# A change to a kernel

A Trainium2 kernel in Tile for eight cores. Each change is traced through the code before it is run; then its result is given, and at the end why.

## The inputs

From the reference program:

~~~python
D_MODEL = 1024
BATCH = 1
SEQ = 512
DEPTH = 2
CHUNK = 64
Q_BLOCK = 128
EPS = 1e-6
SSD_HEAD_DIM = 64
SSD_WIDTH = D_MODEL // 2
SSD_HEADS = SSD_WIDTH // SSD_HEAD_DIM
SSD_GROUPS = 2
SSD_STATE = 64
CONV_WIDTH = 4
XBC_WIDTH = SSD_WIDTH + 2 * SSD_GROUPS * SSD_STATE
POOL_WINDOWS = (2, 4, 8, 16)
POOL_GROUPS = len(POOL_WINDOWS)
POOL_WIDTH = D_MODEL // 4
POOL_GROUP_DIM = POOL_WIDTH // POOL_GROUPS
SB_HEAD_DIM = 64
SB_WIDTH = D_MODEL // 4
SB_HEADS = SB_WIDTH // SB_HEAD_DIM
MIX_WIDTH = SSD_WIDTH + POOL_WIDTH + SB_WIDTH
IN_WIDTH = SSD_WIDTH + XBC_WIDTH + SSD_HEADS + POOL_WIDTH + 3 * SB_WIDTH
PEER_HEADS = 8
PEER_TOPK = 16
N_KEYS = 128
N_EXPERTS = N_KEYS * N_KEYS
PEER_QDIM = 256
PEER_HALF = PEER_QDIM // 2
PEER_BLOCK = 128
kernel_name = "hybrid_ssd_pool_stickbreak_peer"
_drawn_inputs = setup_float32
def setup_float32(seed: int = 0):
    key = jax.random.key(0)
    ks = jax.random.split(key, 22)
    L, D = DEPTH, D_MODEL
    f32 = jnp.float32
    nrm = jax.random.normal
    dt0 = jnp.exp(jax.random.uniform(ks[9], (L, SSD_HEADS), f32,
                                     float(np.log(1e-3)), float(np.log(1e-1))))
    return {
        'x': nrm(ks[0], (BATCH, SEQ, D), f32),
        'c': nrm(ks[1], (BATCH, D), f32),
        'ada_w': nrm(ks[2], (L, D, 6 * D), f32) * (0.5 * D ** -0.5),
        'ada_b': nrm(ks[3], (L, 6 * D), f32) * 0.01,
        'mix_norm_g': 1.0 + 0.05 * nrm(ks[4], (L, D), f32),
        'ffn_norm_g': 1.0 + 0.05 * nrm(ks[5], (L, D), f32),
        'w_in': nrm(ks[6], (L, D, IN_WIDTH), f32) * D ** -0.5,
        'conv_w': nrm(ks[7], (L, CONV_WIDTH, XBC_WIDTH), f32) * CONV_WIDTH ** -0.5,
        'conv_b': nrm(ks[8], (L, XBC_WIDTH), f32) * 0.01,
        'dt_bias': dt0 + jnp.log(-jnp.expm1(-dt0)),
        'a_log': jnp.log(jax.random.uniform(ks[10], (L, SSD_HEADS), f32, 1.0, 16.0)),
        'd_skip': 1.0 + 0.05 * nrm(ks[11], (L, SSD_HEADS), f32),
        'ssd_norm_g': 1.0 + 0.05 * nrm(ks[12], (L, SSD_WIDTH), f32),
        'pool_w': nrm(ks[13], (L, POOL_GROUPS, POOL_GROUP_DIM, POOL_GROUP_DIM), f32) * POOL_GROUP_DIM ** -0.5,
        'pool_scale': 1.0 + 0.1 * nrm(ks[14], (L, POOL_WIDTH), f32),
        'w_out': nrm(ks[15], (L, MIX_WIDTH, D), f32) * MIX_WIDTH ** -0.5,
        'peer_wq': nrm(ks[16], (L, D, PEER_HEADS * PEER_QDIM), f32) * D ** -0.5,
        'peer_keys': nrm(ks[17], (L, PEER_HEADS, 2, N_KEYS, PEER_HALF), f32) * PEER_HALF ** -0.5,
        'peer_u': nrm(ks[18], (L, N_EXPERTS, D), f32) * D ** -0.5,
        'peer_v': nrm(ks[19], (L, N_EXPERTS, D), f32),
        'final_norm_g': 1.0 + 0.05 * nrm(ks[20], (D,), f32),
    }
def setup_float32(seed=0):
    import zlib
    import numpy as np
    out = dict(_drawn_inputs(seed))
    spreads = {}
    factors = {'conv_b': 3.489}
    for name, (base, spread) in spreads.items():
        noise = np.random.default_rng([zlib.crc32(name.encode()), seed]).standard_normal(out[name].shape)
        drawn = base * np.exp(spread * noise) if base else spread * noise
        out[name] = jnp.asarray(drawn.astype(out[name].dtype))
    for name, factor in factors.items():
        out[name] = (out[name] * factor).astype(out[name].dtype)
    return out
def setup_inputs():
    return {k: jnp.asarray(v).astype(jnp.bfloat16) for k, v in setup_float32(0).items()}
~~~

## The kernel

This version passes the check below. Parts that the changes do not touch are left out, as marked.

~~~python
import ml_dtypes
import numpy as np
from concourse import bass, mybir
BF = mybir.dt.bfloat16
F32 = mybir.dt.float32
F16 = mybir.dt.float16
I32 = mybir.dt.int32
AF = mybir.ActivationFunctionType
ALU = mybir.AluOpType
AX = mybir.AxisListType
RG = [list(range(8))]
ALL = ("core_a", "core_b", "hbm")
EPS = 1e-6
NL = 2
WC = 482
def input_shard_spec():
    return {
# ... lines 18 to 21 left out
        "dt_bias": (None, ALL),
        "a_log": (None, ALL),
        "d_skip": (None, ALL),
# ... lines 25 to 27 left out
        "peer_keys": (None, ALL, None, None, None),
        "peer_u": (None, ALL, None),
        "peer_v": (None, ALL, None),
    }
def _consts():
    k = np.arange(128)[:, None]
    m = np.arange(128)[None, :]
    ident = (k == m).astype(np.float32)
    maskneg = np.where(k < m, 0.0, -30000.0)
    mask01 = np.where(k < m, 1.0, 0.0)
# ... lines 38 to 49 stand in the diff
            for tp in range(128):
                for t in range(tp, min(tp + w, 144)):
                    cnt = min(t + 1, w) if kind == 0 else w
                    pool[g, tp, kind, t] = 1.0 / cnt
                pool[g, tp, kind, tp] -= 1.0
    return bfc, fc, pool.reshape(4, 128, 288).astype(ml_dtypes.bfloat16)
def kernel(tc, ins, outs, dbg=None):
    nc = tc.nc
    V, A, P, T, S = nc.vector, nc.scalar, nc.gpsimd, nc.tensor, nc.sync
    ET = mybir.EngineType
    out = outs[0]
    bfc, fc, poolc = _consts()
    bfc_d = nc.inline_tensor(bfc, name="cst_hf")
    fc_d = nc.inline_tensor(fc, name="cst_f32")
# ... lines 64 to 69 left out
    def a2a(o, i, stream=None):
        coll(o, i, "rearrange", "R p S f -> S p R f", stream)
    def ag(o, i):
        coll(o, i, "repeat", "R p f -> S p R f")
    from contextlib import ExitStack
    with ExitStack() as es:
        es.enter_context(tc.manual_schedule(engines={ET.PE, ET.Activation, ET.DVE, ET.Pool, ET.SP}))
        cp = es.enter_context(tc.sbuf_pool(name="cst", bufs=1))
        wp = es.enter_context(tc.sbuf_pool(name="wts", bufs=1))
        up = es.enter_context(tc.sbuf_pool(name="ust", bufs=6))
        sp = es.enter_context(tc.sbuf_pool(name="act", bufs=1))
        s2 = es.enter_context(tc.sbuf_pool(name="act2", bufs=2))
        pp = es.enter_context(tc.psum_pool(name="ps", bufs=8))
        def bank(shape, dt=F32, name="b"):
            return pp.tile(shape, dt, name=name, tag="b")
        c_col = cp.tile([128, 1], BF, name="c_col")
        S.dma_start(out=c_col[:], in_=ins["c"][:, :].rearrange("o p -> p o"))
        ada0 = wp.tile([128, 8456], BF, name="ada0", tag="g16")
# ... lines 88 to 94 stand in the diff
        win_raw = [ada0[:, 6144:8456]]
        S.dma_start(out=win_raw[0][:, 0:1280], in_=ins["w_in"][0, :, 0:1280])
        S.dma_start(out=win_raw[0][:, 1280:2312], in_=ins["w_in"][0, :, 1280:2312])
        st1 = cp.tile([40, 128], BF, name="st1")
        S.dma_start(out=st1[0:16, :], in_=ins["mix_norm_g"][:, :].rearrange("l (k p) -> (l k) p", p=128))
        S.dma_start(out=st1[16:32, :], in_=ins["ffn_norm_g"][:, :].rearrange("l (k p) -> (l k) p", p=128))
        S.dma_start(out=st1[32:40, :], in_=ins["final_norm_g"][:].rearrange("(k p) -> k p", p=128))
        UT = wp.tile([128, 8, 2048], BF, name="UT")
# ... lines 103 to 117 stand in the diff
        V.memset(cs2[:], 0.0)
        cw = ins["conv_w"][:, :, :].rearrange("l k c -> (l k) c")
        cbias = ins["conv_b"]
        S.dma_start(out=cs1[0:8, 0:64], in_=cw[:, bass.ds(pid * 64, 64)])
        S.dma_start(out=cs1[8:10, 0:64], in_=cbias[:, bass.ds(pid * 64, 64)])
        S.dma_start(out=cs1[0:8, 64:128], in_=cw[:, bass.ds((pid // 4) * 64 + 512, 64)])
        S.dma_start(out=cs1[8:10, 64:128], in_=cbias[:, bass.ds((pid // 4) * 64 + 512, 64)])
        S.dma_start(out=cs2[0:8, 64:128], in_=cw[:, bass.ds((pid // 4) * 64 + 640, 64)])
# ... lines 126 to 136 stand in the diff
        S.dma_start(out=pw[:], in_=ins["pool_w"][:, 0, :, :].rearrange("l c d -> c l d"))
        st3 = cp.tile([16, 64], BF, name="st3")
        S.dma_start(out=st3[:], in_=ins["ssd_norm_g"][:, :].rearrange("l (k p) -> (l k) p", p=64))
# ... lines 140 to 157 stand in the diff
                if j >= 16:
                    return
                ntr[l] += 1
                un = ust.pop((l, j))
                pu = bank([128, 8, 128], BF)
                for k in range(8):
                    T.transpose(pu[:, k, :], un[:, 128 * k : 128 * k + 128], identb[:])
                dst = UT[:, :, 128 * j : 128 * j + 128]
                if e == "V":
                    V.tensor_copy(dst, pu[:])
                else:
                    A.copy(dst, pu[:])
        vts = [None, None]
        nv = [0, 0]
        def v_alloc(l):
            vts[l] = wp.tile([128, 16, 1024], BF, name=f"vt{l}", tag="vt")
        def v_load(l, n=1):
            if vts[l] is None:
                return
            for _ in range(n):
# ... lines 178 to 181 left out
                S.dma_start(out=vts[l][:, j, :], in_=ins["peer_v"][l, 128 * j : 128 * j + 128, :])
        wo = [None, None]
        wq = [None, None]
        def load_wo(l):
            t = wo[l] = wp.tile([128, 8, 1024], BF, name=f"wo{l}", tag="wo")
            gate(t[0:1, 0, 0:1])
            src = ins["w_out"]
            for c in range(0, 8, 2):
                S.dma_start(out=t[0:64, c : c + 2, :], in_=src[l, 64 * c : 64 * c + 128, :].rearrange("(c p) d -> p c d", p=64))
            for c in range(0, 8, 4):
                S.dma_start(out=t[64:96, c : c + 4, :], in_=src[l, 512 + 32 * c : 640 + 32 * c, :].rearrange("(c p) d -> p c d", p=32))
                S.dma_start(out=t[96:128, c : c + 4, :], in_=src[l, 768 + 32 * c : 896 + 32 * c, :].rearrange("(c p) d -> p c d", p=32))
        def load_wq(l):
# ... lines 195 to 231 stand in the diff
        xT = cp.tile([128, 8, 64], F32, name="xT")
        sq = sp.tile([128, 8, 64], F16, name="sq")
        A.activation(sq[:], px[:], AF.Square)
        V.tensor_copy(xT[:], px[:])
        psn0 = bank([128, 64])
        for k in range(8):
            T.matmul(psn0[:], lhsT=onesb, rhs=sq[:, k, :], start=(k == 0), stop=(k == 7))
        def bcn(a, n=8):
            return a.unsqueeze(2).to_broadcast([128, n, 64])
        def rstd(psn):
            sd = sp.tile([128, 64], F32, name="sd")
            A.activation(sd[:], psn[:], AF.Sqrt, scale=1.0 / 1024, bias=epst[:])
            rs = sp.tile([128, 64], F32, name="rs")
            V.reciprocal(rs[:], sd[:])
            return rs
        xa = sp.tile([128, 8, 64], F32, name="xa")
# ... lines 248 to 256 stand in the diff
            r = win_raw[l]
            ws = (sp if tag == "act" else wp).tile([128, 8, WC], BF, name="ws", tag=tag)
            for (o, n, src, rep), e in zip(SEGS, engs):
                if rep == 1:
                    d, s_ = ws[:, :, o : o + n], r[:, src : src + 8 * n].rearrange("p (s n) -> p s n", n=n)
                else:
                    d = ws[:, :, o : o + n].rearrange("p (s b) n -> p s b n", b=rep)
                    s_ = r[:, src : src + (8 // rep) * n].rearrange("p (s n) -> p s n", n=n).unsqueeze(2).to_broadcast([128, 8 // rep, rep, n])
                if e == "V":
                    V.tensor_copy(d, s_)
                elif e == "A":
                    A.copy(d, s_)
                else:
                    P.tensor_copy(d, s_)
# ... lines 271 to 276 stand in the diff
        V.tensor_copy(gv[:], pg[:])
        AB = {}
        def ab(l, w, gcol, shs, scs):
            a = cp.tile([128, 8], F32, name=f"A{l}{w}")
            V.scalar_tensor_tensor(a[:], mod[:, l, scs : scs + 8], 1.0, gv[:, gcol : gcol + 8], op0=ALU.add, op1=ALU.mult)
            AB[l, w] = (a, mod[:, l, shs : shs + 8])
        mod_fin(rva, modf[:, 0:16], slice(0, 16), 16)
        ab(0, 0, 0, 0, 8)
        def norm_gather(l, w, psn, first=False):
            sh = AB[l, w][1]
            rs = None if first else rstd(psn)
            hbs = [sp.tile([128, 4, 64], F16, name=f"hb{h}") for h in range(2)]
            hfs = [sp.tile([128, 4, 8, 64], F16, name=f"hf{h}") for h in range(2)]
# ... lines 290 to 297 stand in the diff
            with tc.collective(replica_groups=RG, shared_outs=[hfs[0][:], hfs[1][:]], sems=2) as cc:
                incs = [cc.remote_dma_broadcast_einops(hfs[h][:], hbs[h][:], remote_sem=cc.sems[h], repeat="R p k t -> S p k R t") for h in range(2)]
                for h in range(2):
                    cc.wait_inc(cc.sems[h], incs[h], acquire=[hfs[h][:]])
            return [hfs[k // 4][:, k % 4].rearrange("p r t -> p (r t)") for k in range(8)]
        hk = norm_gather(0, 0, None, True)
        gate(ada0[0:1, 2048:2049])
        for o in range(2048, 6144, 1024):
            S.dma_start(out=ada0[:, o : o + 1024], in_=ins["ada_w"][0, :, o : o + 1024])
        u_load(0, 4)
        load_wo(0)
        load_wq(0)
        pc = bank([128, 2, 10], BF)
        T.transpose(pc[:, 0, :], cs1[:], identb[0:10, 0:10])
        T.transpose(pc[:, 1, :], cs2[:], identb[0:10, 0:10])
        cv = cp.tile([128, 2, 10], F32, name="cv")
# ... lines 314 to 319 stand in the diff
                for j in range(4):
# ... lines 321 to 330 stand in the diff
        A.activation(aneg[:], hdf[:, 1, :], AF.Exp)
        V.tensor_scalar_mul(aneg[:], aneg[:], -1.0)
        dsk = cp.tile([64, NL, 64], F16, name="dsk")
        for l in range(NL):
# ... lines 335 to 341 stand in the diff
        rw = cp.tile([128, 2, 515], F16, name="rw")
        P.memset(rw[:, :, 0:3], 0.0)
        def mixer(l, hk, dg, mid, post):
            w = wl[l]
            wd = [512 - 128 * i for i in range(4)]
            def pj(ps, lo, hi, k0, k1):
                for k in range(k0, k1):
                    T.matmul(ps[:], lhsT=w[:, k, lo:hi], rhs=hk[k], start=(k == 0), stop=(k == 7), skip_group_check=True)
            psq, p1, p2 = bank([128, 512]), bank([128, 512]), bank([128, 512])
# ... lines 351 to 354 left out
            qs = sp.tile([64, 512], F16, name="qs")
            ks = sp.tile([64, 512], F16, name="ks")
            V.tensor_scalar_mul(qs[:], psq[0:64, :], 0.125)
            A.copy(ks[:], psq[64:128, :])
            pt = bank([128, 4, 97])
            for t in range(4):
                for k in range(8):
                    T.matmul(pt[:, t, :], lhsT=hk[k][:, 128 * t : 128 * t + 128], rhs=w[:, k, 384:481], start=(k == 0), stop=(k == 7))
            dt = sp.tile([128, 4], F32, name="dt")
            A.activation(dt[:], pt[:, :, 96], AF.Softplus, bias=hdf[:, 0, l : l + 1])
            xpv = sp.tile([128, 4, 96], F16, name="xpv")
            V.tensor_copy(xpv[:], pt[:, :, 0:96])
# ... lines 367 to 374 stand in the diff
            SPt, W = SW[:, 0], SW[:, 1]
            D, M = SW[:, 2], SW[:, 3]
            zs = []
            for i in range(4):
                z = bank([128, wd[i]])
                T.matmul(z[:], lhsT=ks[:, 128 * i : 128 * i + 128], rhs=qs[:, 128 * i : 512], start=True, stop=False, skip_group_check=True)
                A.activation(SPt[:, i, 0 : wd[i]], z[:], AF.Softplus)
# ... lines 382 to 395 stand in the diff
            for t in range(4):
# ... lines 397 to 442 stand in the diff
            for i in range(4):
                T.matmul(py[:, 128 * i : 512], lhsT=xdt[:, i, :], rhs=M[:, i, 0 : wd[i]], start=False, stop=(i == 3), skip_group_check=True)
            V.tensor_mul(ysend[0:64, :], py[:], a2[0:64, :])
            yr = s2.tile([128, 8, 64], F16, name="yr")
            a2a(yr[:], ysend[:].rearrange("p (s t) -> p s t", s=8))
            if dbg:
                dbg(f"ysend{l}", ysend[:])
            post()
            return yr
        def resid(ps, l, gs, m0, m1, a):
            for m in range(m0, m1):
                V.scalar_tensor_tensor(xT[:, m, :], ps[:, m - m0, :], mod[:, l, gs + m : gs + m + 1], xT[:, m, :], op0=ALU.mult, op1=ALU.add)
            A.activation(sq[:, m0:m1], xT[:, m0:m1], AF.Square)
            if isinstance(a, tuple):
                xa_part(AB[a][0], m0, m1)
            else:
                P.tensor_mul(xh[:, m0:m1], xT[:, m0:m1], bcn(a[:, m0:m1], m1 - m0))
        pf = []
        def ones_mm(psn, m0, m1, last=False):
            for k in range(m0, m1):
                if last:
                    if not pf:
                        pf.extend(bank([64, 4, 128], F16) for _ in range(2))
                    T.transpose(pf[k // 4][:, k % 4, :], xh[:, k, :], ident)
                    T.matmul(psn[:], lhsT=sq[:, k, :], rhs=onesb[:, 0:1], start=(k == 0), stop=(k == 7), skip_group_check=True)
                else:
                    T.matmul(psn[:], lhsT=onesb, rhs=sq[:, k, :], start=(k == 0), stop=(k == 7))
        def mix_out(l, yr, mid, a):
            ysq = sp.tile([64, 8, 64], F16, name="ysq")
            V.tensor_mul(ysq[:], yr[0:64], yr[0:64])
            yg = sp.tile([64, 8, 64], F32, name="yg", tag="yg")
            P.tensor_mul(yg[:], yr[0:64], ssg[:, 8 * l : 8 * l + 8].unsqueeze(2).to_broadcast([64, 8, 64]))
            pn = bank([64, 2, 64])
            for g in range(2):
                for j in range(4):
                    T.matmul(pn[:, g, :], lhsT=onesb[0:64, 0:64], rhs=ysq[:, 4 * g + j, :], start=(j == 0), stop=(j == 3))
            sg = sp.tile([64, 2, 64], F32, name="sg")
            A.activation(sg[:], pn[:], AF.Sqrt, scale=1.0 / 256, bias=epst[0:64])
            rg = sp.tile([64, 2, 64], F32, name="rg")
            V.reciprocal(rg[:], sg[:])
            for g in range(2):
                V.tensor_mul(yr[0:64, 4 * g : 4 * g + 4], yg[:, 4 * g : 4 * g + 4], rg[:, g, :].unsqueeze(1).to_broadcast([64, 4, 64]))
            mid()
            psn = bank([128, 64])
            for q in range(4):
                pw_ = bank([128, 2, 64])
                for m in range(2):
                    for c in range(8):
                        T.matmul(pw_[:, m, :], lhsT=wo[l][:, c, 256 * q + 128 * m : 256 * q + 128 * m + 128], rhs=yr[:, c, :], start=(c == 0), stop=(c == 7))
                resid(pw_[:], l, 16, 2 * q, 2 * q + 2, a)
                if q:
                    ones_mm(psn, 2 * q - 2, 2 * q)
            ones_mm(psn, 6, 8)
            return psn
        RECT = [(0, 1, 16, 0), (1, 2, 8, 16), (2, 4, 5, 24), (4, 8, 3, 34), (8, 16, 1, 46)]
        NCAND = 54
        def ffn(l, hk, vt, a_next, early, vpre, vend):
# ... lines 500 to 545 left out
            code = sp.tile([128, 4, NCAND], I32, name="code")
# ... lines 547 to 555 left out
            V.tensor_sub(cand[:], cand[:], mx[:].unsqueeze(2).to_broadcast([128, 4, NCAND]))
            V.scalar_tensor_tensor(cand[:].bitcast(I32), cand[:].bitcast(I32), -16384, code[:], op0=ALU.bitwise_and, op1=ALU.bitwise_or)
            sel = sp.tile([128, 4, 16], F32, name="sel")
            for t in range(4):
                V.max(sel[:, t, 0:8], cand[:, t, :])
                scr2 = s2.tile([128, NCAND], F32, name="scr2")
                V.match_replace(scr2[:], sel[:, t, 0:8], cand[:, t, :], -3.0e38)
                V.max(sel[:, t, 8:16], scr2[:])
            vals = sp.tile([128, 4, 3, 16], F16, name="vals")
            si = sel[:].bitcast(I32)
            ii = sp.tile([128, 4, 2, 16], I32, name="ii")
            ge = sp.tile([128, 4, 16], F32, name="ge")
            A.activation(ge[:], sel[:], AF.Exp)
# ... lines 569 to 575 left out
            V.tensor_reduce(gs[:], ge[:], axis=AX.X, op=ALU.add)
            V.reciprocal(gs[:], gs[:])
            V.tensor_mul(vals[:, :, 2, :], ge[:], gs[:].unsqueeze(2).to_broadcast([128, 4, 16]))
            pv = bank([48, 4, 128], F16)
            for t in range(4):
                T.transpose(pv[:, t, :], vals[:, t].rearrange("p q e -> p (q e)"), ident)
            vs = sp.tile([48, 512], F16, name="vs", tag="pooled")
            V.tensor_copy(vs[:], pv[:].rearrange("p t c -> p (t c)"))
            kv = s2.tile([128, 3, 64], F16, name="kv")
            with tc.collective(replica_groups=RG, shared_outs=[kv[:]], sems=1) as cc:
                (r,) = cc.sems
                n = 0
                for q in range(3):
                    n += cc.remote_dma_broadcast_einops(kv[:, q, :], vs[16 * q : 16 * q + 16, :], remote_sem=r, rearrange="R e (S t) -> S (R e) t")
                cc.wait_inc(r, n, acquire=[kv[:]])
            U(8)
            U(9)
            Gs = wp.tile([128, 4, 8, 16, 16], F16, name="Gs", tag="wo")
            Gr = wp.tile([128, 4, 8, 16, 16], F16, name="Gr", tag="g16")
# ... lines 595 to 601 stand in the diff
                def kb(q):
                    return kv[:, q, 8 * c : 8 * c + 8].unsqueeze(1).to_broadcast([128, 128, 8])
                V.tensor_tensor(oa[:], iota8[:], kb(0), op=ALU.is_equal)
                V.tensor_mul(oa[:], oa[:], kb(2))
                V.tensor_tensor(ob_[:], iota8[:], kb(1), op=ALU.is_equal)
                for h in range(2):
                    pg_ = bank([128, 4, 128])
                    for tt in range(4):
                        t = 4 * h + tt
                        T.matmul(pg_[:, tt, :], lhsT=ob_[:, :, t], rhs=oa[:, :, t], start=True, stop=True)
                    t0 = 8 * (c % 2) + 4 * h
                    A.copy(Gs[:, c // 2, :, :, t0 : t0 + 4].rearrange("p s i t -> p t (s i)"), pg_[:])
# ... lines 614 to 616 left out
                for j in UAFTER[c]:
# ... lines 618 to 627 left out
            sqrt_table()
            vpre()
            last = not isinstance(a_next, tuple)
            psn = bank([64, 1] if last else [128, 64], name="psn")
            def piece(m0, m1):
                n = m1 - m0
                os_ = s2.tile([128, 8, 2, 64], F16, name="os_")
                orv = s2.tile([128, 8, 2, 64], F16, name="orv")
                for m in range(m0, m1):
                    pm = bank([128, 512])
                    for j in range(16):
                        T.matmul(pm[:], lhsT=vt[:, j, 128 * m : 128 * m + 128], rhs=act[:, j, :], start=(j == 0), stop=(j == 15))
                    A.copy(os_[:, :, m - m0, :], pm[:].rearrange("p (s t) -> p s t", s=8))
                ov, rv = os_[:].rearrange("p s m t -> p s (m t)"), orv[:].rearrange("p s m t -> p s (m t)")
                a2a(rv[:, :, 0 : 64 * n], ov[:, :, 0 : 64 * n])
                def red():
                    pr = bank([128, 2, 64])
                    for r in range(8):
                        T.matmul(pr[:, 0:n, :], lhsT=ident, rhs=orv[:, r, 0:n, :], start=(r == 0), stop=(r == 7))
                    resid(pr[:, 0:n, :], l, 40, m0, m1, a_next)
                return red, (m0, m1)
            prev = None
            pones = []
            for m0, m1 in ((0, 2), (2, 4), (4, 6), (6, 7), (7, 8)):
                cur = piece(m0, m1)
                for o in pones:
                    ones_mm(psn, *o, last)
                pones = []
                if prev:
                    prev[0]()
                    pones.append(prev[1])
                prev = cur
            vend()
            for o in pones:
                ones_mm(psn, *o, last)
            prev[0]()
            ones_mm(psn, *prev[1], last)
            return psn
        def nop(j=0):
# ... lines 667 to 677 stand in the diff
            for o in range(0, 6144, 1024):
                S.dma_start(out=adl1[:, o : o + 1024], in_=ins["ada_w"][1, :, o : o + 1024])
            win_raw.append(adl1[:, 6144:8456])
# ... lines 681 to 694 stand in the diff
        v_alloc(0)
        gate(vts[0][0:1, 0, 0:1])
# ... lines 697 to 709 stand in the diff
            ab(1, 0, 8, 0, 8)
            ab(1, 1, 24, 24, 32)
            dgl.append(mk_dg(1))
            u_load(1, 6)
            load_wo(1)
        def vend0():
            v_alloc(1)
            fill(1, "AVA")
        psn = ffn(0, hk, vts[0], (1, 0), early0, vpre0, vend0)
        if dbg:
            dbg("xT1", xT[:].rearrange("p k t -> p (k t)"))
        hk = norm_gather(1, 0, psn)
        gate(vts[1][0:1, 0, 0:1])
        u_load(1, 3)
        v_load(1, 3)
        fill(1, "AVA")
        u_load(1, 3)
        v_load(1, 8)
        def post1():
            gate(vts[1][0:1, nv[1], 0:1])
# ... lines 730 to 738 stand in the diff
        u_load(1, 16)
        fill(1, "AVAV")
        psn = ffn(1, hk, vts[1], gv[:, 32:40], nop, nop, nop)
        fin = wp.tile([64, 2, 8, 512], BF, name="fin", tag="wo")
        yo = sp.tile([64, 2, 512], BF, name="yo", tag="qy")
        ov = out[0, :, :].rearrange("(r p) d -> p r d", p=64)
        sd = sp.tile([64, 1], F32, name="sdf")
        A.activation(sd[:], psn[:], AF.Sqrt, scale=1.0 / 1024, bias=epst[0:64])
        rs = sp.tile([64, 1], F32, name="rsf")
        V.reciprocal(rs[:], sd[:])
        V.tensor_scalar(yo[:, 0, :], pf[0][:].rearrange("p k d -> p (k d)"), rs[:], None, op0=ALU.mult)
        A.activation(yo[:, 1, :], pf[1][:].rearrange("p k d -> p (k d)"), AF.Copy, scale=rs[:])
        with tc.collective(replica_groups=RG, shared_outs=[fin[:, 0], fin[:, 1]], sems=2) as cc:
            incs = [cc.remote_dma_broadcast_einops(fin[:, h], yo[:, h, :], remote_sem=cc.sems[h], repeat="R p f -> S p R f") for h in range(2)]
            for h in range(2):
                cc.wait_inc(cc.sems[h], incs[h], acquire=[fin[:, h]])
        S.dma_start(out=ov[:, :, 0:512], in_=fin[:, 0])
        A.dma_start(out=ov[:, :, 512:1024], in_=fin[:, 1])
~~~

## The check

Each version is built for the chip and then run in the instruction-level simulator with its race detector on. The run must end, and the outputs must be finite and agree with the reference within bounds. A version can fail by a data race, a semaphore race, a deadlock, NaN or inf, wrong values, a read of memory that it has not written, or a refusal by the build. The simulator fills memory that was never written with NaN and refuses most reads of bytes that still belong to an earlier tile. Tile gives a tile its slot at its first write; tiles of one tag take their slots in the order in which the code first writes them, while other ready work may be reordered; a deadlock over slots is found when the kernel is built.

## Change 1, to the kernel above

~~~diff
--- before.py
+++ after.py
@@ -38,12 +38,10 @@
     negtri = np.where(k >= m, -1.0, 0.0)
     negones = np.full((128, 128), -1.0)
     ones = np.ones((128, 128))
-    bfc = np.concatenate([ident, maskneg, mask01, negtri, negones, ones], 1).astype(np.float16)
-    ll = np.arange(512)[None, :]
-    triext = np.where(k <= ll, 1.0, 0.0)
+    bfc = np.concatenate([ident, maskneg, mask01, negtri, negones, ones, np.where(k <= np.arange(512)[None, :], 1.0, 0.0)], 1).astype(np.float16)
     ssdmask = np.where(m >= k, 0.0, -1e30)
     iota_i = np.broadcast_to(m, (128, 128)).astype(np.int32).view(np.float32)
-    fc = np.concatenate([triext.astype(np.float32), ssdmask.astype(np.float32), iota_i], 1).astype(np.float32)
+    fc = np.concatenate([ssdmask.astype(np.float32), iota_i], 1).astype(np.float32)
     pool = np.zeros((4, 128, 2, 144), np.float32)
     for g, w in enumerate((2, 4, 8, 16)):
         for kind in range(2):
@@ -88,7 +86,7 @@
         S.dma_start(out=ada0[:, 0:2048], in_=ins["ada_w"][0, :, 0:2048])
         x_own = sp.tile([64, 1024], BF, name="x_own", tag="qy")
         A.dma_start(out=x_own[:], in_=ins["x"][0, :, :])
-        cb = cp.tile([128, 768], F16, name="cb")
+        cb = cp.tile([128, 1280], F16, name="cb")
         S.dma_start(out=cb[:], in_=bfc_d[:, :])
         st2 = cp.tile([96, 128], BF, name="st2")
         A.dma_start(out=st2[:], in_=ins["ada_b"][:, :].rearrange("l (k p) -> (l k) p", p=128))
@@ -103,15 +101,53 @@
         ust = {}
         nld = [0, 0]
         ntr = [0, 0]
-        def u_load(l, n=1):
+        def u_load(l, n=1, g=False):
             for _ in range(n):
                 j = nld[l]
                 if j >= 16:
                     return
                 nld[l] += 1
                 un = up.tile([128, 1024], BF, name="un")
+                if g:
+                    gate(un[0:1, 0:1])
                 S.dma_start(out=un[:], in_=ins["peer_u"][l, 128 * j : 128 * j + 128, :])
                 ust[l, j] = un
+        epst = cp.tile([128, 1], F32, name="epst")
+        V.memset(epst[:], EPS)
+        cond = cp.tile([128, 1], BF, name="cond")
+        A.activation(cond[:], c_col[:], AF.Silu)
+        tw = cp.tile([128, 1], F32, name="tw")
+        def sqrt_table():
+            A.activation(tw[:], epst[:], AF.Sqrt)
+        sqrt_table()
+        hd = cp.tile([128, 3, NL], BF, name="hd")
+        for n, nm in enumerate(("dt_bias", "a_log", "d_skip")):
+            A.dma_start(out=hd[:, n, :], in_=ins[nm][:, :].rearrange("l o -> o l").partition_broadcast(128))
+        mod = cp.tile([128, NL, 48], F32, name="mod")
+        adab = cp.tile([128, 96], F32, name="adab")
+        identb = cp.tile([128, 128], BF, name="identb")
+        V.tensor_copy(identb[:], cb[:, 0:128])
+        def mod_mm(t, cnt, o):
+            pm = bank([128, cnt])
+            for j in range(cnt):
+                T.matmul(pm[:, j : j + 1], lhsT=t[:, o + 128 * j : o + 128 * j + 128], rhs=cond[:], start=True, stop=True)
+            sb = cp.tile([128, 48], F32, name="modp")
+            V.tensor_copy(sb[:, 0:cnt], pm[:])
+            rc = cp.tile([128, 8 * 48], F32, name="modr")
+            rv = rc[:, 0 : 8 * cnt].rearrange("p (r f) -> p r f", r=8)
+            ag(rv, sb[:, 0:cnt])
+            return rv
+        def mod_fin(rv, dst, bsl, cnt):
+            red = cp.tile([128, 48], F32, name="modd")
+            V.tensor_reduce(red[:, 0:cnt], rv.rearrange("p r f -> p f r"), axis=AX.X, op=ALU.add)
+            V.tensor_add(dst, red[:, 0:cnt], adab[:, bsl])
+        rva = mod_mm(ada0, 16, 0)
+        pb = bank([128, 96], BF)
+        T.transpose(pb[:], st2[:], identb[0:96, 0:96])
+        V.tensor_copy(adab[:], pb[:])
+        def gate(t):
+            P.memset(t, 0.0)
+        u_load(0, 2, True)
         pid = S.partition_id()
         cs1 = cp.tile([10, 128], BF, name="cs1")
         cs2 = cp.tile([10, 128], BF, name="cs2")
@@ -126,11 +162,8 @@
         S.dma_start(out=cs2[8:10, 64:128], in_=cbias[:, bass.ds((pid // 4) * 64 + 640, 64)])
         pband = cp.tile([128, 2, 144], BF, name="pband")
         S.dma_start(out=pband[:], in_=pool_d[bass.ds(pid // 2, 1), :, :].rearrange("o p (k t) -> (o p) k t", k=2))
-        cf = cp.tile([128, 768], F32, name="cf")
+        cf = cp.tile([128, 256], F32, name="cf")
         S.dma_start(out=cf[:], in_=fc_d[:, :])
-        hd = cp.tile([128, 3, NL], BF, name="hd")
-        for n, nm in enumerate(("dt_bias", "a_log", "d_skip")):
-            S.dma_start(out=hd[:, n, :], in_=ins[nm][:, :].rearrange("l o -> o l").partition_broadcast(128))
         psc = cp.tile([128, NL], BF, name="psc")
         S.dma_start(out=psc[64:96, :], in_=ins["pool_scale"][:, :].rearrange("l d -> d l"))
         pw = cp.tile([64, NL, 32], BF, name="pw")
@@ -140,18 +173,15 @@
         kn = [cp.tile([128, 2, 128], BF, name=f"kn{l}") for l in range(NL)]
         for l in range(NL):
             S.dma_start(out=kn[l][:], in_=ins["peer_keys"][l, 0, :, :, :].rearrange("i k d -> k i d"))
-        u_load(0, 2)
-        def gate(t):
-            P.memset(t, 0.0)
         ident = cb[:, 0:128]
         maskneg = cb[:, 128:256]
         mask01 = cb[:, 256:384]
         negtri = cb[:, 384:512]
         negones = cb[:, 512:640]
         onesb = cb[:, 640:768]
-        triext = cf[:, 0:512]
-        ssdmask = cf[:, 512:640]
-        iota_i = cf[:, 640:768].bitcast(I32)
+        triext = cb[:, 768:1280]
+        ssdmask = cf[:, 0:128]
+        iota_i = cf[:, 128:256].bitcast(I32)
         def fill(l, engs):
             for e in engs:
                 j = ntr[l]
@@ -195,37 +225,7 @@
             wq[l] = wp.tile([128, 8, 256], BF, name=f"wq{l}", tag="wq")
             for k in range(0, 8, 4):
                 S.dma_start(out=wq[l][:, k : k + 4, :], in_=ins["peer_wq"][l, 128 * k : 128 * k + 512, :].rearrange("(k p) n -> p k n", p=128))
-        epst = cp.tile([128, 1], F32, name="epst")
-        V.memset(epst[:], EPS)
-        cond = cp.tile([128, 1], BF, name="cond")
-        A.activation(cond[:], c_col[:], AF.Silu)
-        tw = cp.tile([128, 1], F32, name="tw")
-        def sqrt_table():
-            A.activation(tw[:], epst[:], AF.Sqrt)
-        sqrt_table()
-        mod = cp.tile([128, NL, 48], F32, name="mod")
-        adab = cp.tile([128, 96], F32, name="adab")
-        identb = cp.tile([128, 128], BF, name="identb")
-        V.tensor_copy(identb[:], ident)
-        def mod_mm(t, cnt, o):
-            pm = bank([128, cnt])
-            for j in range(cnt):
-                T.matmul(pm[:, j : j + 1], lhsT=t[:, o + 128 * j : o + 128 * j + 128], rhs=cond[:], start=True, stop=True)
-            sb = cp.tile([128, 48], F32, name="modp")
-            V.tensor_copy(sb[:, 0:cnt], pm[:])
-            rc = cp.tile([128, 8 * 48], F32, name="modr")
-            rv = rc[:, 0 : 8 * cnt].rearrange("p (r f) -> p r f", r=8)
-            ag(rv, sb[:, 0:cnt])
-            return rv
-        def mod_fin(rv, dst, bsl, cnt):
-            red = cp.tile([128, 48], F32, name="modd")
-            V.tensor_reduce(red[:, 0:cnt], rv.rearrange("p r f -> p f r"), axis=AX.X, op=ALU.add)
-            V.tensor_add(dst, red[:, 0:cnt], adab[:, bsl])
         modf = mod[:].rearrange("p l f -> p (l f)")
-        rva = mod_mm(ada0, 16, 0)
-        pb = bank([128, 96], BF)
-        T.transpose(pb[:], st2[:], identb[0:96, 0:96])
-        V.tensor_copy(adab[:], pb[:])
         px = bank([128, 8, 64], BF)
         for k in range(8):
             T.transpose(px[:, k, :], x_own[:, 128 * k : 128 * k + 128], identb[0:64, 0:64])
@@ -248,9 +248,6 @@
         xh = sp.tile([128, 8, 64], F16, name="xh")
         def xa_part(a, m0, m1):
             P.tensor_mul(xa[:, m0:m1], xT[:, m0:m1], bcn(a[:, m0:m1], m1 - m0))
-        rs0 = rstd(psn0)
-        for h in range(2):
-            V.tensor_mul(xa[:, 4 * h : 4 * h + 4], xT[:, 4 * h : 4 * h + 4], rs0[:].unsqueeze(1).to_broadcast([128, 4, 64]))
         wl = []
         SEGS = [(0, 64, 512, 1), (64, 64, 1024, 4), (128, 64, 0, 1), (192, 64, 1152, 4), (256, 64, 1544, 2), (320, 64, 1800, 2), (384, 64, 1288, 2), (448, 32, 2056, 1), (480, 1, 1280, 1), (481, 1, 1280, 1)]
         def win_exchange(l, tag, engs):
@@ -271,6 +268,12 @@
             wl.append(wp.tile([128, 8, WC], BF, name=f"wl{l}", tag="wl"))
             a2a(wl[l][:], ws[:], "w")
         win_exchange(0, "act", "VVAAVVPAPP")
+        sd0 = sp.tile([128, 64], F32, name="sd")
+        A.activation(sd0[:], psn0[:], AF.Sqrt, scale=1.0 / 1024, bias=epst[:])
+        rs0 = sp.tile([128, 64], F32, name="rs")
+        V.reciprocal(rs0[:], sd0[:])
+        for h in range(2):
+            V.tensor_mul(xa[:, 4 * h : 4 * h + 4], xT[:, 4 * h : 4 * h + 4], rs0[:].unsqueeze(1).to_broadcast([128, 4, 64]))
         pg = bank([128, 40], BF)
         T.transpose(pg[:], st1[:], identb[0:40, 0:40])
         gv = cp.tile([128, 40], F32, name="gv")
@@ -290,8 +293,12 @@
             for h in range(2):
                 k = slice(4 * h, 4 * h + 4)
                 if first:
-                    for kk in range(4 * h, 4 * h + 4):
-                        V.tensor_scalar(hbs[h][:, kk - 4 * h, :], xa[:, kk, :], AB[l, w][0][:, kk : kk + 1], sh[:, kk : kk + 1], op0=ALU.mult, op1=ALU.add)
+                    if h:
+                        for kk in range(4, 8):
+                            A.activation(hbs[h][:, kk - 4, :], xa[:, kk, :], AF.Identity, scale=AB[l, w][0][:, kk : kk + 1], bias=sh[:, kk : kk + 1])
+                    else:
+                        V.tensor_mul(xa[:, k], xa[:, k], bcn(AB[l, w][0][:, k], 4))
+                        V.tensor_add(hbs[h][:], xa[:, k], bcn(sh[:, k], 4))
                 else:
                     V.tensor_mul(xa[:, k], xa[:, k], rs[:].unsqueeze(1).to_broadcast([128, 4, 64]))
                     V.tensor_add(hbs[h][:], xa[:, k], bcn(sh[:, k], 4))
@@ -314,6 +321,8 @@
         V.tensor_copy(cv[:], pc[:])
         V.memset(cv[0:64, 1, :], 0.0)
         V.memset(cv[0:64, 1, 3:8:4], 1.0)
+        cvh = cp.tile([128, 2, NL], F32, name="cvh")
+        V.tensor_scalar_mul(cvh[:], cv[:, :, 8:10], 0.5)
         def mk_dg(l):
             dg = cp.tile([128, 2, 4, 128], F16, name="dg", tag="dg")
             for h in range(2):
@@ -321,10 +330,7 @@
                     V.tensor_scalar(dg[:, h, j, :], ident, cv[:, h, 4 * l + j : 4 * l + j + 1], None, op0=ALU.mult)
             return dg
         dg0 = mk_dg(0)
-        pg3 = bank([64, 16], BF)
-        T.transpose(pg3[:], st3[:], identb[0:16, 0:16])
         ssg = cp.tile([64, 16], F32, name="ssg")
-        V.tensor_copy(ssg[:], pg3[:])
         hdf = cp.tile([128, 3, NL], F32, name="hdf")
         V.tensor_copy(hdf[:], hd[:])
         aneg = cp.tile([128, NL], F32, name="aneg")
@@ -335,7 +341,6 @@
             V.tensor_scalar(dsk[:, l, :], ident[0:64, 0:64], hdf[0:64, 2, l : l + 1], None, op0=ALU.mult)
         pcol = cp.tile([128, NL], F32, name="pcol")
         V.tensor_copy(pcol[64:96, :], psc[64:96, :])
-        fill(0, "AV")
         kT = cp.tile([128, NL, 2, 128], F16, name="kT")
         iota8 = cp.tile([128, 128, 8], F16, name="iota8")
         P.tensor_copy(iota8[:], iota_i.unsqueeze(2).to_broadcast([128, 128, 8]))
@@ -367,8 +372,11 @@
             dA = sp.tile([128, 4], F32, name="dA")
             V.tensor_scalar_mul(dA[:], dt[:], aneg[:, l : l + 1])
             EA = sp.tile([128, 2, 4, 128], F32, name="EA", tag="t4")
-            dAb, Ed = EA[:, 0], EA[:, 1]
-            P.tensor_copy(dAb, dA[:].unsqueeze(2).to_broadcast([128, 4, 128]))
+            dAb, Ed = EA[:, 0].rearrange("p a b -> p (a b)").bitcast(F16).rearrange("p (z a b) -> p z a b", z=2, a=4), EA[:, 1]
+            hl = sp.tile([128, 2, 4], F16, name="hl")
+            V.tensor_copy(hl[:, 0, :], dA[:])
+            V.tensor_sub(hl[:, 1, :], dA[:], hl[:, 0, :])
+            P.tensor_copy(dAb, hl[:].unsqueeze(3).to_broadcast([128, 2, 4, 128]))
             pj(p1, 0, 128, 4, 8)
             V.tensor_copy(rw[:, 0, 3:515], p1[:])
             SW = sp.tile([128, 4, 4, 512], F16, name="SW", tag="act")
@@ -382,14 +390,18 @@
                 zs.append(z)
             pj(p2, 128, 256, 4, 8)
             V.tensor_copy(rw[:, 1, 3:515], p2[:])
-            V.tensor_mul(SPt[:, :, 0:128], SPt[:, :, 0:128], mask01.unsqueeze(1).to_broadcast([128, 4, 128]))
+            P.tensor_mul(SPt[:, :, 0:128], SPt[:, :, 0:128], mask01.unsqueeze(1).to_broadcast([128, 4, 128]))
             acts = []
             for h in range(2):
                 pcv = bank([128, 512])
                 for kk in range(4):
                     T.matmul(pcv[:], lhsT=dg[:, h, kk, :], rhs=rw[:, h, kk : kk + 512], start=(kk == 0), stop=(kk == 3))
                 a = sp.tile([128, 512], F16, name=f"a{h}")
-                A.activation(a[:], pcv[:], AF.Silu, bias=cv[:, h, 8 + l : 9 + l])
+                th = s2.tile([128, 512], F32, name="th", tag="os_")
+                xb = s2.tile([128, 512], F32, name="xb", tag="orv")
+                A.activation(th[:], pcv[:], AF.Tanh, scale=0.5, bias=cvh[:, h, l : l + 1])
+                A.activation(xb[:], pcv[:], AF.Identity, scale=0.5, bias=cvh[:, h, l : l + 1])
+                V.scalar_tensor_tensor(a[:], th[:], 1.0, xb[:], op0=ALU.add, op1=ALU.mult)
                 acts.append(a)
             a1, a2 = acts
             pp1 = bank([64, 512])
@@ -397,46 +409,50 @@
                 wt = min(144, 512 - 128 * t)
                 T.matmul(pp1[:, 128 * t : 128 * t + wt], lhsT=xpv[:, t, 0:64], rhs=pband[:, min(t, 1), 0:wt], start=(t == 0), stop=(t == 3), skip_group_check=True)
             pooled = sp.tile([64, 512], F16, name="pooled")
-            V.tensor_copy(pooled[:], pp1[:])
+            A.copy(pooled[:], pp1[:])
+            pac = bank([128, 4])
+            for z in range(2):
+                T.matmul(pac[:], lhsT=triext[:, 0:128], rhs=hl[:, z, :], start=(z == 0), stop=False, skip_group_check=True)
+                for d in range(1, 4):
+                    T.matmul(pac[:, d:4], lhsT=triext[:, 128:256], rhs=hl[:, z, 0 : 4 - d], start=False, stop=(z == 1 and d == 3), skip_group_check=True)
+            Ac = sp.tile([128, 2, 4], F32, name="Ac")
+            V.tensor_copy(Ac[:, 0, :], pac[:])
+            V.tensor_scalar_mul(Ac[:, 1, :], pac[:], -1.0)
+            pab = bank([128, 512])
+            for t in range(4):
+                for z in range(2):
+                    T.matmul(pab[:, 128 * t : 512], lhsT=dAb[:, z, t, :], rhs=triext[:, 0 : 512 - 128 * t], start=(t == 0 and z == 0), stop=(t == 3 and z == 1), skip_group_check=True)
+            for i in range(4):
+                V.scalar_tensor_tensor(Ed[:, i, :], pab[:, 128 * i : 128 * i + 128], Ac[:, 0, i : i + 1], ssdmask, op0=ALU.subtract, op1=ALU.min)
+            ysend = sp.tile([128, 512], F16, name="ysend")
             for i in range(4):
                 z = zs[i]
                 T.matmul(z[:, 0:128], lhsT=ident, rhs=maskneg, start=False, stop=False, skip_group_check=True)
                 T.matmul(z[:], lhsT=negtri, rhs=SPt[:, i, 0 : wd[i]], start=False, stop=(i == 3), skip_group_check=True)
                 for j in range(i + 1, 4):
                     T.matmul(z[:, 128 * (j - i) :], lhsT=negones, rhs=SPt[:, j, 0 : wd[j]], start=False, stop=(j == 3), skip_group_check=True)
-                A.activation(W[:, i, 0 : wd[i]], z[:], AF.Exp)
-            pac = bank([128, 4])
-            T.matmul(pac[:], lhsT=triext[:, 0:128], rhs=dA[:], start=True, stop=False, skip_group_check=True)
-            for d in range(1, 4):
-                T.matmul(pac[:, d:4], lhsT=triext[:, 128:256], rhs=dA[:, 0 : 4 - d], start=False, stop=(d == 3), skip_group_check=True)
-            Ac = sp.tile([128, 2, 4], F32, name="Ac")
-            V.tensor_copy(Ac[:, 0, :], pac[:])
-            V.tensor_scalar_mul(Ac[:, 1, :], pac[:], -1.0)
-            pab = bank([128, 512])
-            for t in range(4):
-                T.matmul(pab[:, 128 * t : 512], lhsT=dAb[:, t, :], rhs=triext[:, 0 : 512 - 128 * t], start=(t == 0), stop=(t == 3), skip_group_check=True)
+            A.activation(D[:, :, 0:128], Ed, AF.Exp)
             for i in range(4):
-                V.scalar_tensor_tensor(Ed[:, i, :], pab[:, 128 * i : 128 * i + 128], Ac[:, 0, i : i + 1], ssdmask, op0=ALU.subtract, op1=ALU.min)
-            A.activation(D[:, :, 0:128], Ed, AF.Exp)
-            for i in range(3):
-                A.activation(D[:, i, 128 : wd[i]], pab[:, 128 * (i + 1) : 512], AF.Exp, bias=Ac[:, 1, i : i + 1])
+                if i < 3:
+                    A.activation(D[:, i, 128 : wd[i]], pab[:, 128 * (i + 1) : 512], AF.Exp, bias=Ac[:, 1, i : i + 1])
+                A.activation(W[:, i, 0 : wd[i]], zs[i][:], AF.Exp)
             ptr = bank([128, 4, 64], F16)
             for i in range(4):
                 T.transpose(ptr[:, i, :], a1[0:64, 128 * i : 128 * i + 128], ident[0:64, 0:64])
             xdt = sp.tile([128, 4, 64], F16, name="xdt")
             V.tensor_mul(xdt[:], ptr[:], dt[:].unsqueeze(2).to_broadcast([128, 4, 64]))
-            ysend = sp.tile([128, 512], F16, name="ysend")
-            pmx = bank([128, 512])
-            T.matmul(pmx[64:96, :], lhsT=pw[:, l, :], rhs=pooled[:], start=True, stop=True, tile_position=(0, 64))
-            V.tensor_scalar(ysend[64:96, :], pmx[64:96, :], pcol[64:96, l : l + 1], None, op0=ALU.mult)
             for i in range(4):
                 pcb = bank([128, wd[i]])
                 T.matmul(pcb[:], lhsT=a1[64:128, 128 * i : 128 * i + 128], rhs=a2[64:128, 128 * i : 512], start=True, stop=True)
                 V.tensor_mul(M[:, i, 0 : wd[i]], pcb[:], D[:, i, 0 : wd[i]])
+            pmx = bank([128, 512])
+            T.matmul(pmx[64:96, :], lhsT=pw[:, l, :], rhs=pooled[:], start=True, stop=True, tile_position=(0, 64))
+            A.activation(ysend[64:96, :], pmx[64:96, :], AF.Copy, scale=pcol[64:96, l : l + 1])
             po = bank([128, 512])
             for i in range(4):
                 T.matmul(po[96:128, 128 * i : 512], lhsT=xpv[:, i, 64:96], rhs=W[:, i, 0 : wd[i]], start=(i == 0), stop=(i == 3), tile_position=(0, 96), skip_group_check=True)
             A.copy(ysend[96:128, :], po[96:128, :])
+            sqrt_table()
             mid()
             py = bank([64, 512])
             T.matmul(py[:], lhsT=dsk[:, l, :], rhs=a1[0:64, :], start=True, stop=False, skip_group_check=True)
@@ -595,7 +611,7 @@
             def coef(q, j):
                 av = act[:, j, :].rearrange("p (r c t) -> p c r t", r=8, c=4)[:, 2 * q : 2 * q + 2]
                 V.tensor_mul(av, av, Gr[:, 2 * q : 2 * q + 2, :, j, :])
-            UAFTER = {0: (10,), 1: (11,), 2: (12,), 3: (13,), 4: (), 5: (14,), 6: (), 7: (15,)}
+            UAFTER = {0: (10,), 1: (11,), 2: (), 3: (12,), 4: (), 5: (13,), 6: (), 7: (14, 15)}
             for c in range(8):
                 oa = s2.tile([128, 128, 8], F16, name="oa", tag="os_")
                 ob_ = s2.tile([128, 128, 8], F16, name="obh", tag="orv")
@@ -667,11 +683,8 @@
             pass
         rvb, rvc = [], []
         def mid0():
-            rvb.append(mod_mm(ada0, 32, 2048))
-            fill(0, "AVA")
-        def post0():
-            mod_fin(rvb[0], modf[:, 16:48], slice(16, 48), 32)
-            ab(0, 1, 16, 24, 32)
+            pass
+        def adl1_setup():
             adl1 = wp.tile([128, 8456], BF, name="adl1", tag="g16")
             gate(adl1[0:1, 0:1])
             u_load(0, 4)
@@ -681,14 +694,22 @@
             for o in range(0, 2312, 1156):
                 S.dma_start(out=win_raw[1][:, o : o + 1156], in_=ins["w_in"][1, :, o : o + 1156])
             rvc.append(adl1)
+        def post0():
+            rvb.append(mod_mm(ada0, 32, 2048))
+            adl1_setup()
+            pg3 = bank([64, 16], BF)
+            T.transpose(pg3[:], st3[:], identb[0:16, 0:16])
+            V.tensor_copy(ssg[:], pg3[:])
             pk = bank([128, NL, 2, 128], BF)
             for l in range(NL):
                 for i in range(2):
                     T.transpose(pk[:, l, i, :], kn[l][:, i, :], identb[:])
             A.copy(kT[:], pk[:])
-            fill(0, "VA")
+            fill(0, "AVA")
+            mod_fin(rvb[0], modf[:, 16:48], slice(16, 48), 32)
+            ab(0, 1, 16, 24, 32)
         yr = mixer(0, hk, dg0, mid0, post0)
-        psn = mix_out(0, yr, lambda: fill(0, "A"), (0, 1))
+        psn = mix_out(0, yr, lambda: fill(0, "AAA"), (0, 1))
         if dbg:
             dbg("xm0", xT[:].rearrange("p k t -> p (k t)"))
         hk = norm_gather(0, 1, psn)
@@ -697,13 +718,13 @@
         u_load(0, 16)
         v_load(0, 16)
         rvc[0] = mod_mm(rvc[0], 48, 0)
-        fill(0, "AVAV")
+        fill(0, "AVAVA")
         dgl = []
         def early0(j):
             if j == 0:
                 win_exchange(1, "wo", "P" * 10)
                 load_wq(1)
-            if j in (0, 2, 3, 4):
+            if j < 5:
                 fill(0, "A")
         def vpre0():
             mod_fin(rvc[0], modf[:, 48:96], slice(48, 96), 48)
@@ -730,9 +751,9 @@
             v_load(1, 1)
             u_load(1, 3)
             v_load(1, 4)
-            fill(1, "VA")
-        yr = mixer(1, hk, dgl[0], lambda: fill(1, "AVA"), post1)
-        psn = mix_out(1, yr, lambda: fill(1, "A"), (1, 1))
+            fill(1, "AVAV")
+        yr = mixer(1, hk, dgl[0], nop, post1)
+        psn = mix_out(1, yr, lambda: fill(1, "AAA"), (1, 1))
         if dbg:
             dbg("xm1", xT[:].rearrange("p k t -> p (k t)"))
         hk = norm_gather(1, 1, psn)
~~~

### Trace

1. The hunks, in order.
 - `_consts`: `triext` moves from `fc` (fp32) into `bfc` (fp16).
 - `cb` grows to 1280 columns; `cf` shrinks to 256.
 - `u_load` gains `g`; the `epst`, `cond`, `mod`, `identb`, `mod_mm`, `rva`, `adab` and `gate` code moves up; `u_load(0, 2, True)` now precedes `pid`; the `hd` DMAs go to the A queue.
 - `triext`, `ssdmask` and `iota_i` are re-sliced.
 - `rs0` moves behind `win_exchange(0, ...)`, under the names sd and rs.
 - First `norm_gather`: half 0 on V, half 1 on A.
 - New `cvh`; the `pg3` transpose and an early fill are removed.
 - Mixer: `hl` hi/lo split, `dAb` as an fp16 view, mask on P, tanh form of Silu using tags os_ and orv, `pac`/`pab` ahead of the z matmuls, `pmx` later, one extra `sqrt_table()`.
 - `UAFTER`, `mid0`, `post0` and the fill counts are rearranged.

2. Constants. Six 128-wide blocks plus 512 give 1280 columns, equal to `cb`; `ssdmask` and iota give 256, equal to `cf`. New slices: `triext = cb[:, 768:1280]`, `ssdmask = cf[:, 0:128]`, iota at 128:256. The entries of `triext` are 0 and 1, exact in fp16. Space: `cb` adds 1024 bytes and `cf` frees 2048.

3. Names in the moved block. `identb` copies `cb[:, 0:128]` directly, since `ident` comes later. `bank` and `ag` stand above it; `st2`, `c_col`, `ada0` and `cb` have DMAs before it. `gate` is defined just before the gated load. `modf` is needed only at `mod_fin(rva, modf[:, 0:16]...)`, later. Every name is bound in time.

4. Can the gated load hang S? The DMA into `un` waits for a Pool memset, which may stand behind the `ag` of `rva`. That needs `sb`, then the PE matmuls, then `ada0[:, 0:2048]` and `c_col`, both issued on S before the gate. Nothing in the chain needs a later S instruction, and the cores run the same order. No cycle.

5. `un` slots, six of them, layer 0. Loads 0–1, then 2–5, make six live with no transpose yet. In `post0`, `u_load(0, 4)` asks for 6–9. Load 6 waits for tile 0, transposed by `fill(0, "AVA")` later in `post0`. S stalls there; does the PE need anything behind that stall? Before the fill PE runs the mixer, `mod_mm(ada0, 32, 2048)`, `pg3` and `pk`; `ada0`, `st3` and `kn` were loaded earlier. The fill frees 0, 1, 2 for 6, 7, 8. Load 9 waits for tile 3, freed by `fill(0, "AAA")` in `mix_out`, ahead of which stand `pn` matmuls on `yr` only; `wo` was loaded before. The adl1 loads follow 9 and are first read by `mod_mm(rvc[0], 48, 0)`, after that fill.

6. Next, tiles 6–9 are live; 10 and 11 fit and 12–15 wait for `fill(0, "AVAVA")`, which takes 6–10. The kernel before the change also stalled here: 8 transposed, 16 asked for, so a load written before the releasing transpose is accepted. The total is 3+3+5 plus five from `early0` with j < 5, giving 16. That needs `early` to be called with j = 1 also; those calls lie in left-out lines.

7. Layer 1. Loaded 12, transposed 6 at the mixer. `post1` asks for 12–14, which wait for `fill(1, "AVAV")` (6–9) right after; only v loads stand behind them on S, first used in `ffn`. `AAA` takes 10–12, load 15 fits, and the last `AVAV` takes 13–15 and returns at `j >= 16`. Counts close.

8. PSUM slots, eight. In the mixer the order is `psq`, `p1`, `p2`, `pt`, z0–z3, `pcv` twice, `pp1`, `pac`, `pab`. Counted as a strict ring, `pab` would take z0's slot, while z0 is finished by PE matmuls written after `pab`. Is the pool a ring? In the passing `ffn(0)`, `psn` is first written after the third piece and then come `pr`, `pm`, `pr`, `pm`, `pr`, three `pu` and `pr`, nine banks, before the last `ones_mm` writes `psn`. A ring of eight would hang there, so slots come from whichever are free. At `pab` the zs hold four; `pcv` is freed by A's Tanh and Identity, `pp1` by `A.copy`, `pac` by V copies, none waiting for later PE work. Afterwards zs, `pab`, `ptr` and two `pcb` make eight; `pab` and zs are released by the A exps already fed. No cycle.

9. hi/lo arithmetic. `EA[:, 0]` is 512 fp32, seen as 1024 fp16 = 2·4·128, disjoint from `Ed`. `hl[:, 0]` is rounded `dA` and `hl[:, 1]` the remainder, so their sum keeps about 22 bits. `pac`: z = 0 starts with the full [128, 4] write, the remaining seven matmuls accumulate, stop at z = 1, d = 3. `pab`: start only at t = 0, z = 0, which covers all 512 columns, so later writes add; the Trainium skill's PSUM page says a matmul without the first flag adds where the bit is set. Operands are now both fp16. Correct.

10. Tanh form: `th` = tanh((p+b)/2), `xb` = (p+b)/2, and (th+1)·xb is Silu(p+b). `cvh` is taken after the memset of `cv[0:64, 1, :]`, so the gate rows have bias 0 as before. Each of `th` and `xb` is 512·4 = 2048 bytes, the same as os_ and orv.

11. Engines. `P.tensor_mul` on `SPt` and the P copy into `dAb` touch only SBUF; the Trainium skill's PSUM page bars GpSimd from PSUM, and no new P operand is there. `A.activation(ysend[64:96, :], pmx[64:96, :], AF.Copy, scale=...)` stays on partitions 64–95. The Identity half of `norm_gather` reads `xa[:, 4:8]` while V rewrites `xa[:, 0:4]`: disjoint. Half 0 computes xa·A + sh, the same value.

12. `ssg` is now written in `post0`, before `mix_out` reads it. `mod_fin(rvb[0], ...)` and `ab(0, 1, ...)` still run before `mix_out`, so `AB[0, 1]` and the gate columns exist. `modr` is consumed before the next `mod_mm`. `adl1` replaces `ada0` only after the 32-column `mod_mm` has read it.

13. `UAFTER` covers 10–15 once each, with 14 and 15 at c = 7. Any `coef` call inside the loop is in left-out lines; the old table also had 15 at c = 7.

14. The riskiest new access is load 9 of `un`, stalled on S until `mix_out` fills; `fill(0, "AAA")` closes it, without needing S. The second is `pab` ahead of the zs, closed by the free slots. Left over are the unseen `early` and `coef` call sites. The forecast is a pass.

Verdict before the run: it passes the check (chance of passing: 83 in 100).

### Result

The version passed the check.

## Why change 1 passed

A near version read memory that it had not written, or went out of bounds:

~~~text
concourse.bass_interp.WorkerFailure: Worker process crashed during simulation: 1 (exit code 1), 2 (exit code 1), 3 (exit code 1), 4 (exit code 1), 5 (exit code 1), 6 (exit code 1), 7 (exit code 1), 8 (exit code 1)
Worker 1 raised RuntimeError: Attempt to read data for sbuf tensor UT_130 (id: 12) accessed memory that's uninitialized
(The other workers' errors are in this exception's `raised`, and on stderr.)
~~~

From that version to this one:

~~~diff
--- before.py
+++ after.py
@@ -426,7 +426,4 @@
                 V.scalar_tensor_tensor(Ed[:, i, :], pab[:, 128 * i : 128 * i + 128], Ac[:, 0, i : i + 1], ssdmask, op0=ALU.subtract, op1=ALU.min)
             ysend = sp.tile([128, 512], F16, name="ysend")
-            pmx = bank([128, 512])
-            T.matmul(pmx[64:96, :], lhsT=pw[:, l, :], rhs=pooled[:], start=True, stop=True, tile_position=(0, 64))
-            A.activation(ysend[64:96, :], pmx[64:96, :], AF.Copy, scale=pcol[64:96, l : l + 1])
             for i in range(4):
                 z = zs[i]
@@ -449,4 +446,7 @@
                 T.matmul(pcb[:], lhsT=a1[64:128, 128 * i : 128 * i + 128], rhs=a2[64:128, 128 * i : 512], start=True, stop=True)
                 V.tensor_mul(M[:, i, 0 : wd[i]], pcb[:], D[:, i, 0 : wd[i]])
+            pmx = bank([128, 512])
+            T.matmul(pmx[64:96, :], lhsT=pw[:, l, :], rhs=pooled[:], start=True, stop=True, tile_position=(0, 64))
+            A.activation(ysend[64:96, :], pmx[64:96, :], AF.Copy, scale=pcol[64:96, l : l + 1])
             po = bank([128, 512])
             for i in range(4):
@@ -725,5 +725,5 @@
                 win_exchange(1, "wo", "P" * 10)
                 load_wq(1)
-            if j in (0, 2, 3, 4):
+            if j < 5:
                 fill(0, "A")
         def vpre0():
~~~

The place most easily broken is the count of layer 0 expert tiles transposed into `UT`, because the change removes the early `fill(0, "AV")` and respreads the rest. `fill` transposes one tile per letter, so all 16 column blocks of `UT` are written only if the letters reach 16. The printed calls give "AVA" (3) in `post0`, "AAA" (3) in `mix_out` and "AVAVA" (5) after `norm_gather`, which is 11. `if j < 5:` followed by `fill(0, "A")` supplies the remaining five, provided `early0` is called for j = 0 to 4; those calls are not printed.

The near version had `if j in (0, 2, 3, 4):` there. That gives four, 15 in all, so the last block, columns 1920 to 2047 of `UT`, had never been written when layer 0's FFN read it. Its message fits: `sbuf tensor UT_130` "accessed memory that's uninitialized". The code's rule is that each of the 16 blocks needs one `fill` letter before its first read; the simulator refuses the FFN matmuls' read of a block never written. The other difference, the later `pmx` matmul and `ysend[64:96, :]` write, touches no byte of `UT`, so it likely plays no part in this message.

On a chip. No chip run of this version is shown, and a pass in the simulator leaves that open.

The trace in hindsight. The forecast was right. Step 6 decided it: 3+3+5 plus five from `early0` is 16, and it named the dependence on j = 1, exactly the line the near version lacked. It rested on left-out calls of `early`; the pass settles that doubt, and the one in step 13 about `coef`.

Step 14 ranks "load 9 of `un`, stalled on S" as the riskiest access; that stall is real and closes, but the near version failed on the coverage of `UT` instead.

Step 8 infers from `ffn` that PSUM slots come from whichever are free; the pass agrees with the absence of a deadlock.

To carry over. When a change respreads work done by a counted helper such as `fill` over several call sites, sum the calls per layer against the blocks that the reader uses, including conditional callers such as `early0`.
